# Forget-gate row of the fox scores: fp32 product replaced by one stacked high/low float32r product

A Trainium2 kernel in raw Bass, reviewed for correctness before it was run.

## The reference

~~~python
import math
import jax, jax.numpy as jnp
from jax import lax
import numpy as np
D_MODEL = 1024
BATCH = 1
SEQ = 256
DEPTH = 2
CHUNK = 64
Q_BLOCK = 128
HEAD_DIM = 64
N_HEADS_DIFF = 4
N_HEADS_SB = 4
N_HEADS_FOX = 4
DIFF_VDIM = 2 * HEAD_DIM
WIDTH_DIFF = N_HEADS_DIFF * DIFF_VDIM
WIDTH_SB = N_HEADS_SB * HEAD_DIM
WIDTH_FOX = N_HEADS_FOX * HEAD_DIM
N_BRANCH = 3
ROPE_THETA = 10000.0
N_EXPERTS = 8
TOP_K = 2
D_FF = 3584
ALPHA = (2 * DEPTH) ** 0.25
BETA = (8 * DEPTH) ** -0.25
N_DENSE = (DEPTH + 1) // 2
N_MOE = DEPTH // 2
SPLIT_SIZES = (
    N_HEADS_DIFF * 2 * HEAD_DIM,
    N_HEADS_DIFF * 2 * HEAD_DIM,
    WIDTH_DIFF,
    WIDTH_SB, WIDTH_SB, WIDTH_SB,
    WIDTH_FOX, WIDTH_FOX, WIDTH_FOX,
    N_HEADS_FOX,
    N_BRANCH * D_MODEL,
)
N_IN = sum(SPLIT_SIZES)
kernel_name = "hybrid_diff_stickbreak_fox_moe_deepnorm"
def layer_norm(x, g, b, eps=1e-5):
    xf = x.astype(jnp.float32)
    mu = jnp.mean(xf, axis=-1, keepdims=True)
    var = jnp.mean(jnp.square(xf - mu), axis=-1, keepdims=True)
    y = (xf - mu) * lax.rsqrt(var + eps) * g.astype(jnp.float32) + b.astype(jnp.float32)
    return y.astype(x.dtype)
def rms_norm(x, g, eps=1e-6):
    xf = x.astype(jnp.float32)
    y = xf * lax.rsqrt(jnp.mean(jnp.square(xf), axis=-1, keepdims=True) + eps) * g.astype(jnp.float32)
    return y.astype(x.dtype)
def rope(x, pos):
    half = x.shape[-1] // 2
    inv = ROPE_THETA ** (-jnp.arange(half, dtype=jnp.float32) / half)
    ang = pos[:, None] * inv[None, :]
    cos, sin = jnp.cos(ang), jnp.sin(ang)
    xf = x.astype(jnp.float32)
    x1, x2 = xf[..., :half], xf[..., half:]
    return jnp.concatenate([x1 * cos - x2 * sin, x2 * cos + x1 * sin], axis=-1).astype(x.dtype)
def _heads(t, n_heads, d):
    B, S, _ = t.shape
    return t.reshape(B, S, n_heads, d).transpose(0, 2, 1, 3)
def _merge_heads(o):
    B, H, S, d = o.shape
    return o.transpose(0, 2, 1, 3).reshape(B, S, H * d)
def _q_blocks(q):
    B, H, S, d = q.shape
    return q.reshape(B, H, S // Q_BLOCK, Q_BLOCK, d).transpose(2, 0, 1, 3, 4)
def _from_blocks(o):
    n, B, H, QB, d = o.shape
    return o.transpose(1, 2, 0, 3, 4).reshape(B, H, n * QB, d)
def diff_attention(q, k, v, lam):
    B, H, _, S, d = q.shape
    n_blk = S // Q_BLOCK
    k_chunk = jnp.arange(S) // CHUNK
    q_blk = q.reshape(B, H, 2, n_blk, Q_BLOCK, d).transpose(3, 0, 1, 2, 4, 5)
    scale = d ** -0.5
    def body(args):
        qb, i = args
        q_chunk = (i * Q_BLOCK + jnp.arange(Q_BLOCK)) // CHUNK
        mask = k_chunk[None, :] <= q_chunk[:, None]
        s = jnp.einsum('bhmqd,bhmkd->bhmqk', qb, k).astype(jnp.float32) * scale
        p = jax.nn.softmax(jnp.where(mask, s, -jnp.inf), axis=-1)
        w = p[:, :, 0] - lam * p[:, :, 1]
        return jnp.einsum('bhqk,bhkv->bhqv', w.astype(v.dtype), v)
    o = lax.map(body, (q_blk, jnp.arange(n_blk)))
    return o.transpose(1, 2, 0, 3, 4).reshape(B, H, S, v.shape[-1])
def stick_breaking_attention(q, k, v):
    B, H, S, d = q.shape
    n_blk = S // Q_BLOCK
    k_pos = jnp.arange(S)
    scale = d ** -0.5
    def body(args):
        qb, i = args
        q_pos = i * Q_BLOCK + jnp.arange(Q_BLOCK)
        mask = k_pos[None, :] < q_pos[:, None]
        z = jnp.einsum('bhqd,bhkd->bhqk', qb, k).astype(jnp.float32) * scale
        u = jnp.where(mask, jax.nn.softplus(z), 0.0)
        suffix = lax.cumsum(u, axis=u.ndim - 1, reverse=True) - u
        log_a = -jax.nn.softplus(-z) - suffix
        a = jnp.where(mask, jnp.exp(jnp.where(mask, log_a, -jnp.inf)), 0.0)
        return jnp.einsum('bhqk,bhkd->bhqd', a.astype(v.dtype), v)
    return _from_blocks(lax.map(body, (_q_blocks(q), jnp.arange(n_blk))))
def forgetting_attention(q, k, v, log_f):
    B, H, S, d = q.shape
    n_blk = S // Q_BLOCK
    k_pos = jnp.arange(S)
    scale = d ** -0.5
    F = jnp.cumsum(log_f, axis=-1)
    F_blk = F.reshape(B, H, n_blk, Q_BLOCK).transpose(2, 0, 1, 3)
    def body(args):
        qb, fq, i = args
        q_pos = i * Q_BLOCK + jnp.arange(Q_BLOCK)
        mask = k_pos[None, :] <= q_pos[:, None]
        s = jnp.einsum('bhqd,bhkd->bhqk', qb, k).astype(jnp.float32) * scale
        s = s + fq[..., :, None] - F[:, :, None, :]
        p = jax.nn.softmax(jnp.where(mask, s, -jnp.inf), axis=-1)
        return jnp.einsum('bhqk,bhkd->bhqd', p.astype(v.dtype), v)
    return _from_blocks(lax.map(body, (_q_blocks(q), F_blk, jnp.arange(n_blk))))
def token_mixers(h, layer, w_in, b_forget, lam_q1, lam_k1, lam_q2, lam_k2, diff_norm_g,
                 w_up_diff, w_up_sb, w_up_fox, w_out):
    B, S, D = h.shape
    pos = jnp.arange(S, dtype=jnp.float32)
    proj = h @ w_in
    offsets = [int(c) for c in np.cumsum(SPLIT_SIZES)[:-1]]
    (dq, dk, dv, sq, sk, sv, fq, fk, fv, f_logit, g_logit) = jnp.split(proj, offsets, axis=-1)
    dq = rope(dq.reshape(B, S, N_HEADS_DIFF, 2, HEAD_DIM).transpose(0, 2, 3, 1, 4), pos)
    dk = rope(dk.reshape(B, S, N_HEADS_DIFF, 2, HEAD_DIM).transpose(0, 2, 3, 1, 4), pos)
    lam_init = 0.8 - 0.6 * math.exp(-0.3 * layer)
    f32 = jnp.float32
    lam = (jnp.exp(jnp.sum(lam_q1.astype(f32) * lam_k1.astype(f32)))
           - jnp.exp(jnp.sum(lam_q2.astype(f32) * lam_k2.astype(f32))) + lam_init)
    o_diff = diff_attention(dq, dk, _heads(dv, N_HEADS_DIFF, DIFF_VDIM), lam)
    o_diff = _merge_heads(rms_norm(o_diff, diff_norm_g) * (1.0 - lam_init))
    o_sb = _merge_heads(stick_breaking_attention(
        _heads(sq, N_HEADS_SB, HEAD_DIM), _heads(sk, N_HEADS_SB, HEAD_DIM),
        _heads(sv, N_HEADS_SB, HEAD_DIM)))
    log_f = jax.nn.log_sigmoid(f_logit.astype(f32) + b_forget.astype(f32)).transpose(0, 2, 1)
    o_fox = _merge_heads(forgetting_attention(
        _heads(fq, N_HEADS_FOX, HEAD_DIM), _heads(fk, N_HEADS_FOX, HEAD_DIM),
        _heads(fv, N_HEADS_FOX, HEAD_DIM), log_f))
    gates = jax.nn.sigmoid(g_logit.reshape(B, S, N_BRANCH, D))
    merged = (gates[:, :, 0] * (o_diff @ w_up_diff)
              + gates[:, :, 1] * (o_sb @ w_up_sb)
              + gates[:, :, 2] * (o_fox @ w_up_fox))
    return merged @ w_out
def swiglu(h, w_gate, w_up, w_down):
    return (jax.nn.silu(h @ w_gate) * (h @ w_up)) @ w_down
def moe_ffn(h, w_router, b_router, w_gate, w_up, w_down):
    B, S, D = h.shape
    hf = h.reshape(B * S, D)
    logits = (hf @ w_router).astype(jnp.float32) + b_router.astype(jnp.float32)
    top_v, top_i = lax.top_k(logits, TOP_K)
    top_w = jax.nn.softmax(top_v, axis=-1)
    combine = jnp.sum(jax.nn.one_hot(top_i, N_EXPERTS, dtype=jnp.float32) * top_w[..., None], axis=1)
    combine = combine.astype(h.dtype)
    out = jnp.zeros_like(hf)
    for e in range(N_EXPERTS):
        out = out + combine[:, e:e + 1] * swiglu(hf, w_gate[e], w_up[e], w_down[e])
    return out.reshape(B, S, D)
def setup_inputs(seed: int = 0) -> dict:
    key = jax.random.key(seed)
    ks = jax.random.split(key, 32)
    f32 = jnp.float32
    n = lambda k, shape: jax.random.normal(k, shape, dtype=f32)
    D = D_MODEL
    col_scale = np.concatenate([
        np.full(SPLIT_SIZES[0] + SPLIT_SIZES[1], 1.0, np.float32),
        np.full(SPLIT_SIZES[2], BETA, np.float32),
        np.full(2 * WIDTH_SB, 1.0, np.float32), np.full(WIDTH_SB, BETA, np.float32),
        np.full(2 * WIDTH_FOX, 1.0, np.float32), np.full(WIDTH_FOX, BETA, np.float32),
        np.full(N_HEADS_FOX + N_BRANCH * D, 1.0, np.float32)])
    return {
        "x": n(ks[0], (BATCH, SEQ, D)),
        "ln_in_g": 1.0 + 0.05 * n(ks[1], (D,)),
        "ln_in_b": 0.02 * n(ks[2], (D,)),
        "w_in": n(ks[3], (DEPTH, D, N_IN)) * (D ** -0.5) * jnp.asarray(col_scale),
        "b_forget": 3.0 + 0.5 * n(ks[4], (DEPTH, N_HEADS_FOX)),
        "lam_q1": 0.1 * n(ks[5], (DEPTH, HEAD_DIM)),
        "lam_k1": 0.1 * n(ks[6], (DEPTH, HEAD_DIM)),
        "lam_q2": 0.1 * n(ks[7], (DEPTH, HEAD_DIM)),
        "lam_k2": 0.1 * n(ks[8], (DEPTH, HEAD_DIM)),
        "diff_norm_g": 1.0 + 0.05 * n(ks[9], (DEPTH, DIFF_VDIM)),
        "w_up_diff": n(ks[10], (DEPTH, WIDTH_DIFF, D)) * (WIDTH_DIFF ** -0.5) * BETA,
        "w_up_sb": n(ks[11], (DEPTH, WIDTH_SB, D)) * (WIDTH_SB ** -0.5) * BETA,
        "w_up_fox": n(ks[12], (DEPTH, WIDTH_FOX, D)) * (WIDTH_FOX ** -0.5) * BETA,
        "w_out": n(ks[13], (DEPTH, D, D)) * (D ** -0.5) * BETA,
        "ln_mix_g": 1.0 + 0.05 * n(ks[14], (DEPTH, D)),
        "ln_mix_b": 0.02 * n(ks[15], (DEPTH, D)),
        "ln_ffn_g": 1.0 + 0.05 * n(ks[16], (DEPTH, D)),
        "ln_ffn_b": 0.02 * n(ks[17], (DEPTH, D)),
        "w_gate_dense": n(ks[18], (N_DENSE, D, D_FF)) * (D ** -0.5),
        "w_up_dense": n(ks[19], (N_DENSE, D, D_FF)) * (D ** -0.5) * BETA,
        "w_down_dense": n(ks[20], (N_DENSE, D_FF, D)) * (D_FF ** -0.5) * BETA,
        "w_router": n(ks[21], (N_MOE, D, N_EXPERTS)) * (D ** -0.5),
        "b_router": 0.01 * n(ks[22], (N_MOE, N_EXPERTS)),
        "w_gate_moe": n(ks[23], (N_MOE, N_EXPERTS, D, D_FF)) * (D ** -0.5),
        "w_up_moe": n(ks[24], (N_MOE, N_EXPERTS, D, D_FF)) * (D ** -0.5) * BETA,
        "w_down_moe": n(ks[25], (N_MOE, N_EXPERTS, D_FF, D)) * (D_FF ** -0.5) * BETA,
    }
def reference(x, ln_in_g, ln_in_b, w_in, b_forget, lam_q1, lam_k1, lam_q2, lam_k2,
              diff_norm_g, w_up_diff, w_up_sb, w_up_fox, w_out, ln_mix_g, ln_mix_b,
              ln_ffn_g, ln_ffn_b, w_gate_dense, w_up_dense, w_down_dense, w_router,
              b_router, w_gate_moe, w_up_moe, w_down_moe):
    h = layer_norm(x, ln_in_g, ln_in_b)
    for l in range(DEPTH):
        y = token_mixers(h, l, w_in[l], b_forget[l], lam_q1[l], lam_k1[l], lam_q2[l],
                         lam_k2[l], diff_norm_g[l], w_up_diff[l], w_up_sb[l], w_up_fox[l],
                         w_out[l])
        h = layer_norm(ALPHA * h + y, ln_mix_g[l], ln_mix_b[l])
        if l % 2 == 0:
            j = l // 2
            y = swiglu(h, w_gate_dense[j], w_up_dense[j], w_down_dense[j])
        else:
            j = l // 2
            y = moe_ffn(h, w_router[j], b_router[j], w_gate_moe[j], w_up_moe[j], w_down_moe[j])
        h = layer_norm(ALPHA * h + y, ln_ffn_g[l], ln_ffn_b[l])
    return h
_drawn_inputs = setup_inputs
def setup_inputs(seed=0):
    import zlib
    import numpy as np
    out = dict(_drawn_inputs(seed))
    spreads = {}
    factors = {'b_forget': 63.664,
     'lam_q1': 7.364,
     'lam_k1': 2.983,
     'lam_q2': 5.02,
     'lam_k2': 6.701,
     'diff_norm_g': 8.0,
     'b_router': 23.538,
     'w_up_fox': 2.863}
    for name, (base, spread) in spreads.items():
        noise = np.random.default_rng([zlib.crc32(name.encode()), seed]).standard_normal(out[name].shape)
        drawn = base * np.exp(spread * noise) if base else spread * noise
        out[name] = __import__('jax').numpy.asarray(drawn.astype(out[name].dtype))
    for name, factor in factors.items():
        out[name] = (out[name] * factor).astype(out[name].dtype)
    return out
~~~

## The kernel before

This version passed the check below.

Parts that the change does not touch are left out, as marked.

~~~python
import math
from collections import namedtuple
from contextlib import ExitStack
import numpy as np
import concourse.bass as bass
from concourse import mybir
F32 = mybir.dt.float32
F32R = mybir.dt.float32r
I32 = mybir.dt.int32
ALU = mybir.AluOpType
ACT = mybir.ActivationFunctionType
AX = mybir.AxisListType.X
P = 128
D = 1024
SEQ = 256
DEPTH = 2
TILES = SEQ // P
KT = D // P
CHUNK = 64
HD = 64
N_EXP = 8
D_FF = 3584
FC = D_FF // 512
ALPHA = (2 * DEPTH) ** 0.25
QKV = 3072
NF = 4
NEG = -1e30
LAM_INIT = [0.8 - 0.6 * math.exp(-0.3 * l) for l in range(DEPTH)]
MIX_UNITS, ITEM_UNITS = 36, 42
MIX_BASE = [0, MIX_UNITS + ITEM_UNITS]
DENSE_BASE = MIX_UNITS
MOE_BASE = 2 * MIX_UNITS + ITEM_UNITS
U_F, U_GATE, U_UP, U_OUT = 12, 14, 26, 32
SLOTS_A, SLOTS = 7, 16
FIRST_SLOTS = (10, 11, 2, 3, 4, 5, 8, 9, 12, 13, 16, 17, 20, 21, 6, 7, 0, 1, 14, 15, 18, 19)
IN_CAT, IN_UPPER, IN_ACT = 20, 21, 18
RING = tuple(slot for slot in FIRST_SLOTS if slot < SLOTS)
LOOP_SLOTS = 14
HRING, MOE_HRING = 4, 3
KIND = "SSBSSBSS"
POS_RANK = [0, 7, 1, 6, 5, 2, 4, 3]
FIRST_EXPERT = N_EXP - 1
CAP = {"B": 128, "S": 64}
SEQUENCE = [(kind, position) for position, kind in enumerate(KIND)]
STATIC_ITEMS = len(SEQUENCE) - 1
ITEM_AT = [MOE_BASE + ITEM_UNITS * i for i in range(len(SEQUENCE))]
LOOP_BASE = ITEM_AT[STATIC_ITEMS]
LEVELS = 3
OVER, PLACES = 5, LEVELS * N_EXP
POSITIONS = 8 + OVER
Groups = namedtuple("Groups", "width units gate up down")
WHOLE = Groups([1024, 1024, 1024, 512], [4, 4, 4, 2], [0, 8, 20, 32], [4, 12, 24, 34], [16, 28, 36, 40])
SMALL_MIX = 1920
RT = 824
GROUPS = [("diff", 1), ("sb", 1), ("fox", 1), ("diff", 0), ("sb", 0), ("fox", 0)]
BANK = [2, 2, 4, 2, 4, 2]
Q_BLK = {"diff": 0, "sb": 8, "fox": 12}
K_BLK = {"diff": 4, "sb": 10, "fox": 14}
CAT_OFF = {"diff": 0, "sb": 512, "fox": 768}
FREED_BY = [0, 1, 1, 2, 3, 4]
ROUNDS_BEFORE = [0, 2, 4, 6, 7, 8]
ROUNDS = 9
JOB = [(0, 0, 2), (0, 1, 3), (1, 0, 4), (1, 1, 5)]
HEADS_JOB = [(1, 0, 4), (1, 1, 5), (0, 0, 2), (0, 1, 4)]
MERGED_JOB = [(0, 0, 6), (1, 0, 7), (0, 1, 4), (1, 1, 5)]
LATE_JOB = [(0, 0, 4), (0, 1, 5), (1, 0, 6), (1, 1, 7)]
SCATTER_BANKS = (4, 5, 6, 7)
COLS = {}
N_CONST = 0
for _name, _n in (("ident", P), ("tri", TILES * SEQ), ("iota", P), ("iota64", P), ("iota8", N_EXP),
                  ("lower", N_EXP * N_EXP), ("tie", N_EXP), ("posrank", N_EXP), ("caps", PLACES), ("overj", OVER),
                  ("mfox", 256), ("mdiff", 256), ("msb", 256),
                  ("cos", TILES * HD), ("sin", TILES * HD), ("negsel", NF * P)):
    COLS[_name] = (N_CONST, N_CONST + _n)
    N_CONST += _n
PARAM_LOADS = 6
def mix_words(k):
    if U_F <= k < U_GATE:
        return 4 * NF
    return 1024 if U_UP <= k < U_OUT and (k - U_UP) % 3 else 2048
def constants():
    c = np.zeros((P, N_CONST), np.float32)
    def put(name, value):
        a, b = COLS[name]
        c[:, a:b] = np.broadcast_to(value, (P, b - a))
    p = np.arange(P)
    s = np.arange(SEQ)
    put("ident", np.eye(P))
    put("tri", np.concatenate([(p[:, None] + P * k <= s[None, :]) for k in range(TILES)], 1))
    put("iota", p[None, :] + 1)
    put("iota64", p[None, :] % 64 + 1)
    put("iota8", np.arange(N_EXP)[None, :])
    put("lower", np.tril(np.ones((N_EXP, N_EXP)), -1).reshape(1, -1))
    put("tie", np.array([1e6 if e == FIRST_EXPERT else 7.0 - e for e in range(N_EXP)])[None, :])
    put("posrank", np.array(POS_RANK)[None, :])
    put("caps", np.array([CAP[k] + CAP["S"] * i for i in range(LEVELS) for k in KIND])[None, :])
    put("overj", np.arange(OVER)[None, :])
    q, k = p[:, None] + P, np.arange(SEQ)[None, :]
    put("mfox", np.where(k <= q, 0.0, NEG))
    put("mdiff", np.where(k // CHUNK <= q // CHUNK, 0.0, NEG))
    put("msb", np.where(k < q, 0.0, NEG))
    half = HD // 2
    inv = (np.float32(10000.0) ** (-np.arange(half, dtype=np.float32) / np.float32(half))).astype(np.float32)
    ang = (s.astype(np.float32)[:, None] * inv[None, :]).astype(np.float32)
    cos, sin = np.cos(ang), np.sin(ang)
    put("cos", np.concatenate([np.tile(cos[P * t:P * t + P], (1, 2)) for t in range(TILES)], 1))
    put("sin", np.concatenate([np.concatenate([-sin[P * t:P * t + P], sin[P * t:P * t + P]], 1) for t in range(TILES)], 1))
    put("negsel", np.repeat(-np.eye(P, NF), P, axis=1))
    return c
def mixer_stream(w_in, w_up_diff, w_up_sb, w_up_fox, w_out):
    stream = np.zeros((DEPTH, MIX_UNITS, P, 2048), w_in.dtype)
    def put(k, w, r0, r1, c0, c1):
        part = w[:, r0:r1, c0:c1].reshape(DEPTH, -1, P, c1 - c0).transpose(0, 2, 1, 3)
        stream[:, k, :, 0:mix_words(k)] = part.reshape(DEPTH, P, -1)
    for hk in range(2):
        r = 512 * hk
        for cc in range(6):
            put(2 * cc + hk, w_in, r, r + 512, 512 * cc, 512 * cc + 512)
            put(U_GATE + 2 * cc + hk, w_in, r, r + 512, QKV + NF + 512 * cc, QKV + NF + 512 * cc + 512)
        put(U_F + hk, w_in, r, r + 512, QKV, QKV + NF)
        for cc in range(2):
            put(U_OUT + 2 * hk + cc, w_out, r, r + 512, 512 * cc, 512 * cc + 512)
    for cc in range(2):
        for b, w in enumerate((w_up_diff, w_up_sb, w_up_fox)):
            put(U_UP + 3 * cc + b, w, 0, w.shape[1], 512 * cc, 512 * cc + 512)
    return stream
def item_stream(w_gate, w_up, w_down):
    n = w_gate.shape[0]
    stream = np.empty((n, ITEM_UNITS, P, 2048), w_gate.dtype)
    for f in range(FC):
        k = 6 * f - 2 if f else 0
# ... lines 132 to 156 left out
LAST_PARAMS = slot_of(LOOP_BASE - SLOTS + LOOP_SLOTS)
SLOT_USES = {}
PREVIOUS_IN_SLOT = {}
# ... lines 160 to 163 left out
USES_PER_ITEM = ITEM_UNITS // LOOP_SLOTS
PAIR_USES = {}
for _g in range(MOE_BASE, LOOP_BASE + ITEM_UNITS, 2):
    PAIR_USES[_g] = PAIR_USES[_g + 1] = 1 + sum(slot_of(x) == slot_of(_g) for x in range(MOE_BASE, _g, 2))
SPLIT_UNITS = [g for g in range(LOOP_BASE + ITEM_UNITS)
               if g < MOE_BASE or SEQUENCE[max(i for i, a in enumerate(ITEM_AT) if a <= g)][0] != "S"]
PIECES = 4
IN_PIECES = [0] + [ITEM_AT[i] for i, (_kind, _) in enumerate(SEQUENCE) if _kind == "B"]
SPLIT_INDEX = {_g: _q + (PIECES - 1) * sum(_p <= _g for _p in IN_PIECES) for _q, _g in enumerate(SPLIT_UNITS)}
F_PART = {_b + U_F + _hk: _hk for _b in MIX_BASE for _hk in range(2)}
FULL_UNITS = [g for g in SPLIT_UNITS if g not in F_PART]
FULL_MIX = MOE_BASE - len(F_PART)
HI_SLOT = {_g: _q % HRING if _g < MOE_BASE else (2, 3, 1)[(_q - FULL_MIX) % MOE_HRING]
           for _q, _g in enumerate(FULL_UNITS)}
HI_BEFORE = {_g: ([x for x in FULL_UNITS[:_q] if HI_SLOT[x] == HI_SLOT[_g]] or [None])[-1]
             for _q, _g in enumerate(FULL_UNITS)}
HI_LAST = [max(x for x in FULL_UNITS if x < MOE_BASE and HI_SLOT[x] == s) for s in range(HRING)]
for _g, _hk in F_PART.items():
    HI_BEFORE[_g] = ([x for x in F_PART if x < _g and F_PART[x] == _hk] or [None])[-1]
def build(nc, x, consts, ln_in, w_mix, b_forget, lam_qk, diff_g,
          ln_mix, ln_ffn, w_router, b_router, w_item, out):
    with ExitStack() as ctx:
        cursor = [18 * 1024]
        def at(name, shape, dt, offset):
            return nc.alloc_sbuf_tensor_at(name, shape, dt, offset=offset)
        def size(shape):
            return (int(np.prod(shape[1:])) * 4 + 31) // 32 * 32
        def place(name, shape, dt=F32):
            offset = cursor[0]
            cursor[0] += size(shape)
            return at(name, shape, dt, offset)
        top = 229344 // 64 * 64
# ... lines 196 to 198 left out
        def ring_at(slot):
            return ring_a_at + slot * 8192 if slot <= SLOTS_A else ring_b_at + place_in_b(slot) * 8192
        ring_a_at = cursor[0]
        cursor[0] += SLOTS_A * 8192
        raw_a = at("raw_a", [P, SLOTS_A + 1, 2048], F32, ring_a_at)
        lo_a = at("lo_a", [P, SLOTS_A + 1, 2048], F32R, ring_a_at)
        w_hi_at = cursor[0]
        w_hi = place("w_hi", [P, HRING, 2048], F32R)
        h = place("h", [P, TILES, D])
        act_at = cursor[0]
        act_hi = place("act_hi", [P, KT, SEQ], F32R)
        act_lo = place("act_lo", [P, KT, SEQ], F32R)
        cat_at = cursor[0]
        cat = place("cat", [P, TILES, D])
        small = place("small", [P, 64])
        f_hi = place("f_hi", [P, 2, 4 * NF], F32R)
        cst_at = cursor[0]
        cst = place("cst", [P, N_CONST])
        shared_at = (cst_at + COLS["mfox"][0] * 4 + 31) // 32 * 32
        small_mix = place("small_mix", [P, SMALL_MIX])
        p_at = cursor[0]
        ln_at = p_at
        prob_even = place("prob_even", [P, 2048])
        prob_odd = place("prob_odd", [P, 1024])
        gates_at = top - 56 * 1024
        assert cursor[0] <= gates_at, cursor[0]
        cursor[0] = gates_at
        gates = place("gates", [P, TILES, 3, D])
        sb_tmp = place("sb_tmp", [P, 1024])
        wT = place("wT", [P, 2, 4, P])
        v_sb = place("v_sb", [P, TILES, D])
        qkT_at = cursor[0]
        qkT = place("qkT", [P, 16, SEQ])
        assert cursor[0] <= top, cursor[0]
        q_stage = at("q_stage", [P, 2, TILES, 512], F32, p_at)
        ln_gb = at("ln_gb", [P, 2, D], F32, p_at)
        hd_hi = at("hd_hi", [P, KT, SEQ], F32R, qkT_at)
        hd_lo = at("hd_lo", [P, KT, SEQ], F32R, qkT_at + KT * SEQ * 4)
        cursor[0] = gates_at
        d_sig = place("d_sig", [P, TILES, 512])
        d_hid = place("d_hid", [P, TILES, 512])
        dhid_hi = place("dhid_hi", [P, 2, TILES, 4, P], F32R)
        dhid_lo = place("dhid_lo", [P, 2, TILES, 4, P], F32R)
        assert cursor[0] <= gates_at + TILES * 3 * D * 4
        ln_gb_last = at("ln_gb_last", [P, 2, D], F32, ring_at(LAST_PARAMS))
        raw_x = at("raw_x", [P, 2, 2048], F32, w_hi_at + 2 * 8192)
# ... lines 245 to 248 left out
        lo_b = at("lo_b", [P, SLOTS - SLOTS_A - 1, 2048], F32R, ring_b_at)
        x_rt = at("x_rt", [P, KT, SEQ], F32, act_at)
        cursor[0] = act_at
        x_hi = place("x_hi", [P, KT, P], F32R)
        x_lo = place("x_lo", [P, KT, P], F32R)
        hid_hi = place("hid_hi", [P, KT, P], F32R)
        hid_lo = place("hid_lo", [P, KT, P], F32R)
        cursor[0] = shared_at
        rt = place("rt", [P, RT])
        sig_at = cursor[0]
# ... lines 259 to 282 left out
        def raw_pair(slot):
            if slot >= SLOTS:
                return (raw_act if slot == IN_ACT else raw_x).rearrange("p a n -> p (a n)")
            both = raw_a[:, slot:slot + 2, :] if slot <= SLOTS_A else raw_b[:, place_in_b(slot):place_in_b(slot) + 2, :]
            return both.rearrange("p a n -> p (a n)")
        def w_lo(slot):
            return lo_a[:, slot, :] if slot <= SLOTS_A else lo_b[:, place_in_b(slot), :]
        def w_upper(g):
            return f_hi[:, F_PART[g], :] if g in F_PART else w_hi[:, HI_SLOT[g], :]
        def c(name):
            a, b = COLS[name]
            return cst[:, a:b]
        ident = c("ident")
        iota = c("iota")
        tri = c("tri").rearrange("p (k s) -> p k s", k=TILES)
        used, used_mix = [0], [0]
        sq = sb_tmp[:, 0:512]
        def scratch(n):
            a = used_mix[0]
            used_mix[0] += n
            return small_mix[:, a:a + n]
        def kept(n):
            a = used[0]
            used[0] += n
            return small[:, a:a + n]
        lamq = scratch(DEPTH * 4 * HD).rearrange("p (l m d) -> p l m d", l=DEPTH, m=4)
        diffg = scratch(P)
        bfc = scratch(DEPTH)[0:NF, :]
        diffg2 = scratch(DEPTH * P).rearrange("p (l f) -> p l f", l=DEPTH)
        lam_s = scratch(2)
        lam_e = scratch(2)
        lam = scratch(1)
        lprod = scratch(2 * HD).rearrange("p (m d) -> p m d", m=2)
        neg_lam = scratch(1)
        f_x = scratch(SEQ)[0:NF, :]
        f_l = scratch(SEQ)[0:NF, :]
        f_col = scratch(8).rearrange("p (t m) -> p t m", t=TILES)
        negmax = scratch(8)
        psum_s = scratch(8)
        rsum = scratch(8)
        f_row = scratch(SEQ)[0:NF, :]
        assert used_mix[0] <= SMALL_MIX, used_mix[0]
        b_rt = kept(N_EXP)
        mv = kept(TILES * 2).rearrange("p (t m) -> p t m", t=TILES)
        bst = kept(TILES * 12).rearrange("p (t c m) -> p t c m", t=TILES, c=2)
        rv = kept(4)
        idle = kept(1)
        rr = kept(4)
        rn = kept(4)
        half_sums = kept(TILES * 2)
        minus_mean = kept(TILES)
        spread = kept(TILES)
# ... lines 335 to 371 left out
        itab = ctx.enter_context(nc.sbuf_tensor("itab", [P, 16], I32))
        w_rt = ctx.enter_context(nc.sbuf_tensor("w_rt", [P, KT, N_EXP], F32))
        ps = ctx.enter_context(nc.psum_tensor("ps", [P, 8, 512], F32))
        def sem(name):
            return ctx.enter_context(nc.semaphore(name))
# ... lines 377 to 397 left out
        s_rv = sem("variance_ready")
        s_rr = sem("root_ready")
        s_mn = sem("mean_ready")
        s_sq = sem("squares_summed")
        s_idle = sem("one_ready")
        s_lam = sem("lambda_sums")
        s_lame = sem("lambda_exps")
        s_rope = sem("rope_done")
        s_qev = sem("qkv_copied")
        s_qt = sem("qk_transposed")
        s_qte = sem("qk_copied")
        s_fx = sem("forget_logit")
        s_fln = sem("forget_softplus")
        s_F = sem("forget_sums_turned")
        s_Fr = sem("forget_sums")
        s_Fc = sem("forget_col_copied")
        s_sc = sem("scores_done")
        s_scr = sem("scores_read")
        s_sbl = sem("sb_log_done")
        s_ei = sem("exp_input")
        s_ex = sem("exp_done")
        s_w = sem("weights_ready")
        s_wt = sem("weights_transposed")
        s_wte = sem("weights_copied")
        s_pv = sem("pv_done")
        s_pve = sem("pv_copied")
        s_rms = sem("rms_done")
        s_gl = sem("gate_logits_copied")
        s_sg = sem("gates_done")
        s_gm = sem("branches_gated")
        s_pch = sem("first_branches_added")
# ... lines 429 to 471 left out
        FIRST_BANKS = (4, 5)
        WHOLE_UNIT = (slice(0, 2048),)
        UNIT_PIECES = tuple(slice(2048 // PIECES * piece, 2048 // PIECES * (piece + 1)) for piece in range(PIECES))
        BIG = [k != "S" for k, _ in SEQUENCE]
# ... lines 476 to 540 left out
        def _(sp):
# ... lines 542 to 572 left out
            for k in range(4):
                first_load(k)
            sp.dma_start(cst[:, P:N_CONST], consts[:, P:N_CONST]).then_inc(s_cst, 16)
            for l in range(DEPTH):
                for k in range(0 if l else 4, MIX_UNITS):
# ... lines 578 to 622 left out
        def _(pool):
            pool.wait_ge(s_raw[3], 16)
            pool.dma_start(lamq, lam_qk.rearrange("(o l) m d -> o l m d", o=1).to_broadcast([P, DEPTH, 4, HD])).then_inc(s_par, 16)
            for l in range(DEPTH):
                pool.dma_start(bfc[:, l:l + 1], b_forget[l:l + 1].rearrange("o f -> f o")).then_inc(s_par, 16)
# ... lines 628 to 642 left out
        def _(act):
# ... lines 644 to 680 left out
            def mixer(l):
# ... lines 682 to 740 left out
                def exps(g):
# ... lines 742 to 745 left out
                    if kind == "sb":
                        nc.scalar.activation(buf[:, 0:m * keys], sb_tmp[:, 0:m * keys], ACT.Exp).then_inc(s_ex, 1)
                        return
                    for j in range(m):
# ... lines 750 to 973 left out
        def _(dve):
# ... lines 975 to 979 left out
            def split(g, n=2048):
                slot = slot_of(g)
                dve.wait_ge(s_hi, SPLIT_INDEX[g] + 1)
                nc.vector.tensor_tensor(w_lo(slot)[:, 0:n], raw(slot)[:, 0:n],
                                        w_upper(g)[:, 0:n].bitcast(F32), ALU.subtract).then_inc(s_lo, 1)
            seeds = [0]
            def refine(n, out_ap):
# ... lines 987 to 1073 left out
            def transposed_lo(job, hi, lo, steps=range(4), layout=JOB):
                for step in steps:
# ... lines 1076 to 1078 left out
                    nc.vector.tensor_tensor(lo[part], ps[:, bank, :].rearrange("p (k n) -> p k n", k=4),
                                            hi[part].bitcast(F32), ALU.subtract).then_inc(s_tpl, 1)
            def mixer(l):
                nb = MIX_BASE[l]
# ... lines 1083 to 1111 left out
                dve.wait_ge(s_used, nb + (U_F + 2))
                nc.vector.tensor_scalar(f_x, ps[0:NF, 6, 0:SEQ], bfc[:, l:l + 1], None, ALU.add).then_inc(s_fx, 1)
                dve.wait_ge(s_fln, l + 1)
                link(nc.vector.scalar_tensor_tensor(f_l, f_x, 0.0, f_l, ALU.min, ALU.subtract))
                nc.vector.tensor_tensor_scan(f_row, f_l, f_l, 0.0, ALU.add, ALU.min).then_inc(s_Fr, 1)
                dve.wait_ge(s_lame, l + 1)
                link(nc.vector.tensor_tensor(lam, lam_e[:, 0:1], lam_e[:, 1:2], ALU.subtract))
                link(nc.vector.tensor_scalar(neg_lam, lam, LAM_INIT[l], -1.0, ALU.add, ALU.mult))
                def group_first(g):
# ... lines 1121 to 1160 left out
                    dve.sem_inc(s_scr, 1)
                    link(nc.vector.tensor_reduce(negmax[:, 0:m], b3, AX, ALU.max, negate=True))
                    dve.sem_inc(s_ei, 1)
                def group_last(g):
                    kind, t = GROUPS[g]
                    m, keys = groups_of(kind, t)
                    if kind == "sb":
                        return
                    b3 = prob(g)[:, 0:m * keys].rearrange("p (m k) -> p m k", m=m)
                    dve.wait_ge(s_ex, l * 6 + (g + 1))
                    link(nc.vector.reciprocal(rsum[:, 0:m], psum_s[:, 0:m]))
                    if kind == "diff":
                        link(nc.vector.tensor_scalar(rsum[:, 4:8], rsum[:, 4:8], neg_lam, None, ALU.mult))
                    ins = nc.vector.tensor_tensor(b3, b3, rsum[:, 0:m].unsqueeze(2).to_broadcast([P, m, keys]), ALU.mult)
                    if kind == "diff":
                        link(ins)
# ... lines 1177 to 1180 left out
                    o = cat[:, t, 0:512]
                    o3 = o.rearrange("p (h v) -> p h v", h=4)
                    dve.wait_ge(s_pve, l * 6 + (g + 1))
                    link(nc.vector.tensor_tensor(sq, o, o, ALU.mult))
                    link(nc.vector.tensor_reduce(rv[:, 0:4], sq.rearrange("p (h v) -> p h v", h=4), AX, ALU.add))
                    nc.vector.tensor_scalar(rv[:, 0:4], rv[:, 0:4], 0.25 / P, 0.25e-6, ALU.mult, ALU.add).then_inc(s_rv, 1)
                    if meanwhile:
                        meanwhile()
                    refine(4, rn[:, 0:4])
                    link(nc.vector.tensor_tensor(o3, o3, rn[:, 0:4].unsqueeze(2).to_broadcast([P, 4, P]), ALU.mult))
                    nc.vector.tensor_tensor(o3, o3, diffg.unsqueeze(1).to_broadcast([P, 4, P]), ALU.mult).then_inc(s_rms, 1)
                split(nb + U_GATE + 3)
                group_first(0)
                dve.wait_ge(s_F, l + 1)
                nc.vector.tensor_copy(f_col, ps[:, 7, 0:TILES * NF].rearrange("p (t f) -> p t f", t=TILES)).then_inc(s_Fc, 1)
                group_last(0)
                split(nb + U_GATE + 4)
                for g in range(1, 5):
                    group_first(g)
                    split(nb + U_GATE + 2 * g + 3, words(U_GATE + 2 * g + 3))
                    group_last(g)
                    if g == 4:
                        group_first(5)
                    split(nb + U_GATE + 2 * g + 4, words(U_GATE + 2 * g + 4))
                    if g == 2:
                        rms(0)
                split(nb + U_UP + 1, words(U_UP + 1))
                group_last(5)
                rms(3, lambda: transposed_lo(l * 4 + 1, hd_hi, hd_lo, (0, 1), HEADS_JOB))
                split(nb + U_UP + 2, words(U_UP + 2))
                transposed_lo(l * 4 + 1, hd_hi, hd_lo, (2, 3), HEADS_JOB)
# ... lines 1212 to 1260 left out
            def dense():
# ... lines 1262 to 1273 left out
                def hidden_lo(f):
                    dve.wait_ge(s_dth, f + 1)
                    nc.vector.tensor_tensor(dhid_lo[:, f % 2].rearrange("p t b n -> p t (b n)"), ps[:, 2:4, :],
                                            dhid_hi[:, f % 2].rearrange("p t b n -> p t (b n)").bitcast(F32), ALU.subtract).then_inc(s_dtl, 1)
                splits(3, 4)
                gate_silu(0)
# ... lines 1280 to 1302 left out
            def copy_down_lo(it):
                for half in range(2):
                    cols = slice(512 * half, 512 * half + 512)
                    dve.wait_ge(s_dA, it.n * 2 + (half + 1))
                    nc.vector.tensor_tensor(d_lo[:, cols], ps[:, 4 + half, :], d_hi[:, cols].bitcast(F32), ALU.subtract).then_inc(s_dV, 1)
            def add_item(n, col):
                dve.wait_ge(s_res, 1)
# ... lines 1310 to 1315 left out
            def tokens_lo(n, banks):
                for b in range(2):
                    dve.wait_ge(s_xh, n * 2 + (b + 1))
                    nc.vector.tensor_tensor(x_lo[:, 4 * b:4 * b + 4, :], ps[:, banks[b], :].rearrange("p (k n) -> p k n", k=4),
                                            x_hi[:, 4 * b:4 * b + 4, :].bitcast(F32), ALU.subtract).then_inc(s_xl, 1)
            def gather_matrix(col, big):
                for t in range(TILES):
# ... lines 1323 to 1328 left out
            def item(it, before=None, split_from=0, lists=None):
                def splits(first, last, of=it):
                    for k in range(first, last + 1):
# ... lines 1332 to 1335 left out
                        for piece, cols in enumerate(parts):
                            dve.wait_ge(s_hi, of.split(k) + 2 - len(parts) + piece)
                            nc.vector.tensor_tensor(w_lo(slot)[:, cols], raw(slot)[:, cols], w_hi[:, of.hi_slot(k), cols].bitcast(F32),
                                                    ALU.subtract).then_inc(s_lo, 1)
                def gate_silu(g):
                    dve.wait_ge(s_sig, it.n * 4 + (g + 1))
# ... lines 1342 to 1357 left out
                def hidden_lo(g):
                    if it.big:
                        n = it.of.width[g] // P
                        dve.wait_ge(s_th, it.n * 4 + (g + 1))
                        nc.vector.tensor_tensor(hid_lo[:, 0:n, :].rearrange("p b n -> p (b n)"),
                                                sums(6, n * P),
                                                hid_hi[:, 0:n, :].rearrange("p b n -> p (b n)").bitcast(F32), ALU.subtract).then_inc(s_tl, 1)
                ahead = [5, 6, 8, 10, 11, 14, 15, 16, 18, 19, 22, 26, 30, 34, 36, 38, 41]
                def splits_to(m):
# ... lines 1367 to 1405 left out
                splits_to(11)
                gate_silu(2)
                splits_to(12)
                hidden(2)
                splits_to(13)
                hidden_lo(2)
                splits_to(14)
                gate_silu(3)
                splits_to(15)
                hidden(3)
                splits_to(16)
                hidden_lo(3)
                if it.x_big():
                    tokens_lo(it.n + 1, it.next_banks())
                    splits(0, 2, it.next_split())
            nc.vector.memset(tiny, 0.25e-5)
            nc.vector.memset(idle, 1.0).then_inc(s_idle, 1)
            def first_split(piece):
                cols = slice(512 * piece, 512 * piece + 512)
                dve.wait_ge(s_hi, piece + 1)
                nc.vector.tensor_tensor(w_lo(slot_of(0))[:, cols], raw(slot_of(0))[:, cols],
                                        w_upper(0)[:, cols].bitcast(F32), ALU.subtract).then_inc(s_lo, 1)
            def first_normalise(t):
                halves = [slice(0, 512), slice(512, 1024)]
                for cols in halves:
                    ins = nc.vector.scalar_tensor_tensor(h[:, t, cols], h[:, t, cols], mv[:, t, 0:1], ln_gb[:, 0, cols],
                                                         ALU.subtract, ALU.mult)
                link(ins)
                for cols in halves:
                    nc.vector.scalar_tensor_tensor(h[:, t, cols], h[:, t, cols], rn[:, t:t + 1], ln_gb[:, 1, cols],
                                                   ALU.mult, ALU.add).then_inc(s_h, 1)
# ... lines 1437 to 1444 left out
            first_normalise(0)
            transposed_lo(0, act_hi, act_lo, (0,))
            first_split(0)
            first_split(1)
            transposed_lo(0, act_hi, act_lo, (1,))
            first_split(2)
            first_split(3)
            first_normalise(1)
            transposed_lo(0, act_hi, act_lo, (2,))
            split(1)
            transposed_lo(0, act_hi, act_lo, (3,))
            dve.wait_ge(s_h, norm_done(0, TILES - 1, 1))
            dve.sem_inc(s_lnd, 1)
            split(2)
            dve.wait_ge(s_cst, 16)
            mixer(0)
            dense()
            mixer(1)
            nc.vector.memset(tab, 0.0)
            nc.vector.tensor_copy(vals[:, 4, :], c("iota8"))
            e16 = [P, TILES, N_EXP]
            e88 = [P, N_EXP, N_EXP]
            e288 = [P, TILES, N_EXP, N_EXP]
            def wide(a):
                return a.to_broadcast(e16)
            dve.wait_ge(s_lg, 1)
            link(nc.vector.tensor_tensor(logits, ps[:, 0:TILES, 0:N_EXP], b_rt.unsqueeze(1).to_broadcast(e16), ALU.add))
            other, own = logits.unsqueeze(2).to_broadcast(e288), logits.unsqueeze(3).to_broadcast(e288)
            lower = c("lower").rearrange("p (a b) -> p a b", a=N_EXP).unsqueeze(1).to_broadcast(e288)
            nc.vector.tensor_tensor(pair_gt, other, own, ALU.is_gt)
            link(nc.vector.tensor_tensor(pair_eq, other, own, ALU.is_equal))
# ... lines 1476 to 1480 left out
            link(nc.vector.tensor_scalar(oh1, ahead, 0.0, None, ALU.is_equal))
            link(nc.vector.tensor_tensor(oh2, sel, oh1, ALU.subtract))
            link(nc.vector.tensor_tensor(ahead, oh2, oh1, ALU.subtract))
            link(nc.vector.tensor_tensor(ahead, ahead, logits, ALU.mult))
            nc.vector.tensor_reduce(dd.rearrange("p t e -> p (t e)"), ahead, AX, ALU.add).then_inc(s_rd, 1)
            dve.wait_ge(s_rk, 1)
            link(nc.vector.tensor_tensor(rkm, ps[:, 6, 0:TILES * N_EXP].rearrange("p (t e) -> p t e", t=TILES), sel, ALU.mult))
            gather_matrix(lambda t: rkm[:, t, FIRST_EXPERT:FIRST_EXPERT + 1], False)
            link(nc.vector.tensor_copy(cnt, ps[:, 7, 0:N_EXP]))
            def positions():
# ... lines 1491 to 1580 left out
        def _(pe):
            def product(dst, xh, xl, wh, wl, start, stop):
                nc.tensor.matmul(dst, xh, wh, start=start, stop=False)
                nc.tensor.matmul(dst, xh, wl, start=False, stop=False)
# ... lines 1585 to 1630 left out
            def very_first_units():
# ... lines 1632 to 1642 left out
                pe.wait_ge(s_tpl, 3)
                unit_tile(0, 1, 1, range(0, 4), 512, act_hi, act_lo, True, False).then_inc(s_used, 1)
                pe.wait_ge(s_lo, SPLIT_INDEX[1] + 1)
                unit_tile(1, 0, 0, range(4, 8), 512, act_hi, act_lo, False, True)
                pe.wait_ge(s_tpl, 4)
                unit_tile(1, 1, 1, range(4, 8), 512, act_hi, act_lo, False, True).then_inc(s_used, 1)
            def mixer(l):
                nb = MIX_BASE[l]
# ... lines 1651 to 1696 left out
                for hk in range(2):
                    g = nb + U_F + hk
                    pe.wait_ge(s_lo, SPLIT_INDEX[g] + 1)
                    wh, wl = parts(g)
                    for j in range(4):
                        kt = 4 * hk + j
                        ins = product(ps[0:NF, 6, 0:SEQ], wh[:, NF * j:NF * j + NF], wl[:, NF * j:NF * j + NF],
                                      act_hi[:, kt, :], act_lo[:, kt, :], kt == 0, kt == KT - 1)
                    ins.then_inc(s_used, 1)
                def scores(g):
                    kind, t = GROUPS[g]
                    m, keys = groups_of(kind, t)
                    if g == 0:
                        pe.wait_ge(s_qte, l * 2 + 2)
                        pe.wait_ge(s_qev, l * 4 + 4)
                    else:
                        pe.wait_ge(s_scr, l * 6 + FREED_BY[g])
                    if kind == "fox" and g == 2:
                        pe.wait_ge(s_Fr, l + 1)
                    z = scores_of(g)
                    def dst(j):
                        pos = place_of(g, j)
                        o = pos % (m // 2) * keys
                        return z[:, pos // (m // 2), o:o + keys]
                    for blk in range(m // 2):
                        for j in (2 * blk, 2 * blk + 1):
                            r = HD * (j % 2)
                            q = qkT[r:r + HD, Q_BLK[kind] + blk, t * P:t * P + P]
                            k = qkT[r:r + HD, K_BLK[kind] + blk, 0:keys]
                            ins = nc.tensor.matmul(dst(j), q, k, start=True, stop=kind != "fox")
                        if kind == "fox":
                            for j in (2 * blk, 2 * blk + 1):
                                a = COLS["negsel"][0] + j * P
                                ins = nc.tensor.matmul(dst(j), cst[0:NF, a:a + P], f_row[:, 0:keys], start=False, stop=True)
                    ins.then_inc(s_sc, 1)
                def turn_weights(g):
                    kind, t = GROUPS[g]
                    m, keys = groups_of(kind, t)
                    buf = prob(g)
                    if kind == "sb":
                        pe.wait_ge(s_ex, l * 6 + (g + 1))
                    else:
                        pe.wait_ge(s_w, l * 4 + {0: 1, 2: 2, 3: 3, 5: 4}[g])
                    if g == 0:
                        pe.wait_ge(s_Fc, l + 1)
                    else:
                        pe.wait_ge(s_pve, l * 6 + (g if t else g - 1))
                    for r in range(t + 1):
                        for hh in range(4):
                            o = (hh if kind == "diff" else place_of(g, hh)) * keys + r * P
                            ins = nc.tensor.transpose(ps[:, turned_bank(g, r), hh * P:hh * P + P], buf[:, o:o + P], ident)
                        ins.then_inc(s_wt, 1)
                def heads(g):
                    kind, t = GROUPS[g]
                    pe.wait_ge(s_wte, l * ROUNDS + (ROUNDS_BEFORE[g] + t + 1))
                    width = P if kind == "diff" else HD
                    for hh in range(4):
                        for r in range(t + 1):
                            v0 = CAT_OFF[kind] + hh * width
                            ins = nc.tensor.matmul(ps[:, heads_bank(g), hh * width:(hh + 1) * width],
                                                   wT[:, turned_bank(g, r) - 6, hh, :],
                                                   v_sb[:, r, v0:v0 + width], start=(r == 0), stop=(r == t))
# ... lines 1759 to 1764 left out
                gate_unit(0, 1)
                pe.wait_ge(s_Fr, l + 1)
                for t in range(TILES):
                    ins = nc.tensor.transpose(ps[:, 7, NF * t:NF * t + NF], f_row[:, t * P:t * P + P], ident[0:NF, 0:NF])
                ins.then_inc(s_F, 1)
                keep_warm(6, 6)
# ... lines 1771 to 1828 left out
                transposes(lambda t, half: pe.wait_ge(s_mrg, l * 4 + 4), cat, (2, 3), MERGED_JOB)
                unit_tile(g, 1, 3, range(0, 4), 512, act_hi, act_lo, True, False).then_inc(s_used, 1)
                pe.wait_ge(s_tpl, l * 16 + 12)
                for t in range(TILES):
# ... lines 1833 to 1905 left out
            def scatter(n):
                pe.wait_ge(s_sTe, n + 1)
                pe.wait_ge(s_dV, n * 2 + 2)
                for q, bank in enumerate(SCATTER_BANKS):
                    t, half = q // 2, q % 2
                    cols = slice(512 * half, 512 * half + 512)
                    nc.tensor.matmul(ps[:, bank, :], scat[:, t, :], d_hi[:, cols], start=True, stop=False)
                    nc.tensor.matmul(ps[:, bank, :], scat[:, t, :], d_lo[:, cols], start=False, stop=True).then_inc(s_cb, 1)
            def item(it, before=None):
                def project(g, first, bank, second_half=None):
# ... lines 1916 to 2057 left out
            for q, bank in enumerate(SCATTER_BANKS):
# ... lines 2059 to 2061 left out
                nc.tensor.matmul(ps[:, bank, :], scat[:, t, :].bitcast(F32), d_end[:, 512 * half:512 * half + 512],
                                 start=True, stop=True).then_inc(s_cb, 1)
def kernel(**inputs):
    import numpy as _np
# ... lines 2066 to 2087 left out
    for name, value in sent.items():
        value = _np.ascontiguousarray(value)
        arrays[f"in_{name}"] = value
        args.append(nc.dram_tensor(f"in_{name}", value.shape, _mybir.dt.from_np(value.dtype), kind="ExternalInput").ap())
    args.append(nc.dram_tensor("out_h", (1, SEQ, D), F32, kind="ExternalOutput").ap())
# ... lines 2093 to 2096 left out
~~~

## The change

The forgetting attention adds −F[k] to each score through a selector matmul, which so far ran in fp32 with a contraction of four rows. The change splits F into a float32r high part on partitions 0–3 and a float32r remainder on partitions 32–35. The selector gains a second diagonal, so one float32r matmul over 36 rows adds both parts. The pair reuses the columns of the softplus scratch, the rows between the parts are zeroed once, and a new semaphore tells the tensor engine when the pair is ready.

~~~diff
--- before.py
+++ after.py
@@ -23,8 +23,9 @@
 FC = D_FF // 512
 ALPHA = (2 * DEPTH) ** 0.25
 QKV = 3072
 NF = 4
+LO_ROW = 32
 NEG = -1e30
 LAM_INIT = [0.8 - 0.6 * math.exp(-0.3 * l) for l in range(DEPTH)]
 MIX_UNITS, ITEM_UNITS = 36, 42
 MIX_BASE = [0, MIX_UNITS + ITEM_UNITS]
@@ -69,9 +70,9 @@
 N_CONST = 0
 for _name, _n in (("ident", P), ("tri", TILES * SEQ), ("iota", P), ("iota64", P), ("iota8", N_EXP),
                   ("lower", N_EXP * N_EXP), ("tie", N_EXP), ("posrank", N_EXP), ("caps", PLACES), ("overj", OVER),
                   ("mfox", 256), ("mdiff", 256), ("msb", 256),
-                  ("cos", TILES * HD), ("sin", TILES * HD), ("negsel", NF * P)):
+                  ("cos", TILES * HD), ("sin", TILES * HD), ("align", 3), ("negsel", NF * P)):
     COLS[_name] = (N_CONST, N_CONST + _n)
     N_CONST += _n
 PARAM_LOADS = 6
 def mix_words(k):
@@ -104,9 +105,10 @@
     ang = (s.astype(np.float32)[:, None] * inv[None, :]).astype(np.float32)
     cos, sin = np.cos(ang), np.sin(ang)
     put("cos", np.concatenate([np.tile(cos[P * t:P * t + P], (1, 2)) for t in range(TILES)], 1))
     put("sin", np.concatenate([np.concatenate([-sin[P * t:P * t + P], sin[P * t:P * t + P]], 1) for t in range(TILES)], 1))
-    put("negsel", np.repeat(-np.eye(P, NF), P, axis=1))
+    both = np.eye(P, NF) + np.eye(P, NF, -LO_ROW)
+    put("negsel", np.repeat(-both, P, axis=1))
     return c
 def mixer_stream(w_in, w_up_diff, w_up_sb, w_up_fox, w_out):
     stream = np.zeros((DEPTH, MIX_UNITS, P, 2048), w_in.dtype)
     def put(k, w, r0, r1, c0, c1):
@@ -214,8 +216,9 @@
         f_hi = place("f_hi", [P, 2, 4 * NF], F32R)
         cst_at = cursor[0]
         cst = place("cst", [P, N_CONST])
         shared_at = (cst_at + COLS["mfox"][0] * 4 + 31) // 32 * 32
+        small_mix_at = cursor[0]
         small_mix = place("small_mix", [P, SMALL_MIX])
         p_at = cursor[0]
         ln_at = p_at
         prob_even = place("prob_even", [P, 2048])
@@ -314,9 +317,11 @@
         lam = scratch(1)
         lprod = scratch(2 * HD).rearrange("p (m d) -> p m d", m=2)
         neg_lam = scratch(1)
         f_x = scratch(SEQ)[0:NF, :]
+        f_pair = at("f_pair", [P, SEQ], F32R, small_mix_at + used_mix[0] * 4)
         f_l = scratch(SEQ)[0:NF, :]
+        negsel = at("negsel", [P, NF * P], F32R, cst_at + COLS["negsel"][0] * 4)
         f_col = scratch(8).rearrange("p (t m) -> p t m", t=TILES)
         negmax = scratch(8)
         psum_s = scratch(8)
         rsum = scratch(8)
@@ -409,8 +414,9 @@
         s_fx = sem("forget_logit")
         s_fln = sem("forget_softplus")
         s_F = sem("forget_sums_turned")
         s_Fr = sem("forget_sums")
+        s_Fp = sem("forget_sums_in_parts")
         s_Fc = sem("forget_col_copied")
         s_sc = sem("scores_done")
         s_scr = sem("scores_read")
         s_sbl = sem("sb_log_done")
@@ -1192,8 +1198,10 @@
                 split(nb + U_GATE + 3)
                 group_first(0)
                 dve.wait_ge(s_F, l + 1)
                 nc.vector.tensor_copy(f_col, ps[:, 7, 0:TILES * NF].rearrange("p (t f) -> p t f", t=TILES)).then_inc(s_Fc, 1)
+                link(nc.vector.tensor_copy(f_pair[0:NF, :], f_row))
+                nc.vector.tensor_tensor(f_pair[LO_ROW:LO_ROW + NF, :], f_row, f_pair[0:NF, :].bitcast(F32), ALU.subtract).then_inc(s_Fp, 1)
                 group_last(0)
                 split(nb + U_GATE + 4)
                 for g in range(1, 5):
                     group_first(g)
@@ -1417,8 +1425,9 @@
                 hidden_lo(3)
                 if it.x_big():
                     tokens_lo(it.n + 1, it.next_banks())
                     splits(0, 2, it.next_split())
+            nc.vector.memset(f_pair[0:2 * LO_ROW, :].bitcast(F32), 0.0)
             nc.vector.memset(tiny, 0.25e-5)
             nc.vector.memset(idle, 1.0).then_inc(s_idle, 1)
             def first_split(piece):
                 cols = slice(512 * piece, 512 * piece + 512)
@@ -1456,8 +1465,9 @@
             dve.wait_ge(s_h, norm_done(0, TILES - 1, 1))
             dve.sem_inc(s_lnd, 1)
             split(2)
             dve.wait_ge(s_cst, 16)
+            nc.vector.tensor_copy(negsel[0:2 * LO_ROW, :], c("negsel")[0:2 * LO_ROW, :])
             mixer(0)
             dense()
             mixer(1)
             nc.vector.memset(tab, 0.0)
@@ -1711,9 +1721,9 @@
                         pe.wait_ge(s_qev, l * 4 + 4)
                     else:
                         pe.wait_ge(s_scr, l * 6 + FREED_BY[g])
                     if kind == "fox" and g == 2:
-                        pe.wait_ge(s_Fr, l + 1)
+                        pe.wait_ge(s_Fp, l + 1)
                     z = scores_of(g)
                     def dst(j):
                         pos = place_of(g, j)
                         o = pos % (m // 2) * keys
@@ -1725,10 +1735,10 @@
                             k = qkT[r:r + HD, K_BLK[kind] + blk, 0:keys]
                             ins = nc.tensor.matmul(dst(j), q, k, start=True, stop=kind != "fox")
                         if kind == "fox":
                             for j in (2 * blk, 2 * blk + 1):
-                                a = COLS["negsel"][0] + j * P
-                                ins = nc.tensor.matmul(dst(j), cst[0:NF, a:a + P], f_row[:, 0:keys], start=False, stop=True)
+                                ins = nc.tensor.matmul(dst(j), negsel[0:LO_ROW + NF, j * P:j * P + P], f_pair[0:LO_ROW + NF, 0:keys],
+                                                       start=False, stop=True)
                     ins.then_inc(s_sc, 1)
                 def turn_weights(g):
                     kind, t = GROUPS[g]
                     m, keys = groups_of(kind, t)
~~~

## The check

The check is the build for the chip, then a run in the instruction-level simulator with its race detector on. The run must end, and the outputs must be finite and agree with the reference within bounds. The ways it can end:

A. it passes
B. a data race: two accesses to the same memory (SBUF, PSUM or DRAM) that nothing orders, a PSUM bank conflict among them
C. a semaphore race: a wait that different increments can meet, or an increment or clear that is not ordered with a wait and can change what the wait sees
D. deadlock or hang: instructions wait on each other for ever, whether the build finds the cycle, the simulator stops, or the run times out
E. NaN or inf turns up in an output or on the way
F. wrong values: finite, but they differ from the reference by more than the check allows
G. a read of memory that was never written or still holds another tile's data, or an access out of bounds
H. the build refuses the kernel: no space, an operand or instruction that the hardware rules do not allow, or a check of the builder such as low-precision accumulation
I. the chip stops the program with an error

## The review, before the run

**Uninitialised rows.** This is the first risk, because the matmul reads `f_pair[0:LO_ROW + NF, 0:keys]`, which is rows 0–35. Rows 0–3 and 32–35 are written in every layer. Rows 4–31 come only from `nc.vector.memset(f_pair[0:2 * LO_ROW, :].bitcast(F32), 0.0)`.
- `f_l` shares these columns but is cut to `[0:NF, :]`, so the softplus and its DVE update leave rows 4–31 zero for both layers.
- No other `scratch` call returns these columns. The MoE overlay from `shared_at` is, in the code shown, only written after `mixer(1)`.

**Layout.**
- Scratch before `f_l` adds up to 1288 words. The byte offset is 5152 = 161·32, and `f_pair` covers exactly `f_l`'s 256 columns.
- `negsel` now starts at column 2040, byte 8160 = 255·32. The padded size of `cst` stays 10208 bytes (2549 words rounded up before, 2552 words now), so nothing after it moves.
- `np.eye(P, NF, -LO_ROW)` puts ones at rows 32–35, matching the low rows. All other selector rows are zero, and `align` is zero as well.

**Selector rounding.** The in-place `tensor_copy(negsel[0:2 * LO_ROW, :], ...)` follows `dve.wait_ge(s_cst, 16)`. The values 0 and −1 are exact. PE sees it through `s_Fp`, which a much later instruction on the same engine raises.

**Same-engine order.**
- The scan writes `f_row`, and the two linked lambda operations come after it. The scan has therefore finished before `f_row` is copied and before `f_l`'s bytes are overwritten.
- The high copy is itself linked before the subtraction reads it.
- Both inputs of the subtraction start at partition 0. Only the output starts at 32, a quadrant boundary.

**Reuse across layers.** PE's last read of the pair in layer 0 is `scores(5)`, which raises `s_sc`. DVE consumes group 5's scores before layer 1. It then raises `s_fx`, and ACT writes `f_l` only after that. The layer 1 writes to the pair are ordered by the same chain.

**Semaphore counts.** `s_Fp` rises once per layer, and `pe.wait_ge(s_Fp, l + 1)` asks for 1 and then 2. `s_Fr` still guards the transposes of `f_row`.

**Deadlock.** DVE raises `s_Fp` only after `dve.wait_ge(s_F, l + 1)`, so PE must issue the `f_row` transposes before `scores(2)`.
- `FREED_BY[2]` is 1, so `scores(2)` must already wait for DVE to read group 0.
- The transposes sit directly after `gate_unit(0, 1)`, in the time that read takes. The later calls are hidden, but this order is by far the likeliest.
- `s_Fp` precedes `group_last(0)`, so `turn_weights(0)` forms no cycle with it.

**PSUM.** The destination, the start and stop flags and the order after the q·k products are unchanged. The row tile grows from 4 to 36 rows at base 0 and is still disjoint from rows 64–127. It adds no row-tile overlap that the passing version lacked. The widths of 128 and 256 fit a bank.

**Numerics.** High plus remainder keeps nearly all of fp32. With `b_forget` scaled by 63.664, the logits sit near 190, so `log_sigmoid` underflows and F is essentially zero in this check. Rounding cannot move the result. Only a NaN in the padding could, and the memset closes that.

**Least trust.** The memset writes the float32r operand through an fp32 view. If the build insists that every producer of a float32r matmul operand rounds to float32r, this fp32 writer could be refused. The copy of an already exact `negsel` hints that its author respects such a rule. Zero is exact in either format, and nothing shown says a memset is rejected. A float32r contraction of 36 rows and one more semaphore are smaller build risks.

Chances: A 70%, B 4%, C 1%, D 6%, E 1%, F 3%, G 3%, H 11%, I 1%.

Forecast: A.

## The result

The version failed with a data race.

~~~text
PsumBankConflict: PSUM bank conflict (core 0): PE WRITE(ps) and the earlier PE WRITE(ps) both use PSUM bank 5, partitions 0-31, and nothing orders them: the earlier instruction is PE instruction #636 and engine PE is only synchronized with PE instructions through #576. PSUM collision: two Tensor Engine matmuls from different row tiles (stationary operands at SBUF partitions 64 and 0, tiling mode 64x128) write the same PSUM bank quadrant (partitions 0-127 and 0-127) without ordering. The PE array runs different row tiles of one tiling mode concurrently; on trn2 this is NRT error 1004 (PSUM_COLLISION) at 4 or more fp32 columns per matmul and silently wrong sums at 1-2 columns. Order the two with a semaphore wait, or put them on different banks. (neuron-cc's scheduler fences such pairs, in a pass concourse does not run; Tile serializes the accesses to each PSUM bank.)
Prior Instruction I-5175 :  PE Matmult out=[dt.float32@ps_set+2560:[[4096, 128], [1, 256]]] in=[dt.float32@qkT_66_set+265728:[[4096, 64], [1, 256]], dt.float32@qkT_66_set+265344:[[4096, 64], [1, 128]]] start_tensor_calc=True stop_tensor_calc=False tile_size=(64, 128) tile_position=(64, 0) 
Current Instruction I-5177 :  PE Matmult out=[dt.float32@ps_set+2560:[[4096, 128], [1, 256]]] in=[dt.float32r@f_pair_98_set:[[256, 36], [1, 256]], dt.float32r@negsel_99_set+128:[[512, 36], [1, 128]]] start_tensor_calc=False stop_tensor_calc=True tile_size=(64, 128) tile_position=(0, 0) 
~~~

## The repair

A later version passed the same check. Against the failing version:

~~~diff
--- before.py
+++ after.py
@@ -18,19 +18,19 @@
 KT = D // P
 CHUNK = 64
 HD = 64
 N_EXP = 8
 D_FF = 3584
 FC = D_FF // 512
 ALPHA = (2 * DEPTH) ** 0.25
 QKV = 3072
 NF = 4
-LO_ROW = 32
+LO_ROW = 96
 NEG = -1e30
 LAM_INIT = [0.8 - 0.6 * math.exp(-0.3 * l) for l in range(DEPTH)]
 MIX_UNITS, ITEM_UNITS = 36, 42
 MIX_BASE = [0, MIX_UNITS + ITEM_UNITS]
 DENSE_BASE = MIX_UNITS
 MOE_BASE = 2 * MIX_UNITS + ITEM_UNITS
 U_F, U_GATE, U_UP, U_OUT = 12, 14, 26, 32
 SLOTS_A, SLOTS = 7, 16
 FIRST_SLOTS = (10, 11, 2, 3, 4, 5, 8, 9, 12, 13, 16, 17, 20, 21, 6, 7, 0, 1, 14, 15, 18, 19)
@@ -1420,19 +1420,19 @@
                 splits_to(14)
                 gate_silu(3)
                 splits_to(15)
                 hidden(3)
                 splits_to(16)
                 hidden_lo(3)
                 if it.x_big():
                     tokens_lo(it.n + 1, it.next_banks())
                     splits(0, 2, it.next_split())
-            nc.vector.memset(f_pair[0:2 * LO_ROW, :].bitcast(F32), 0.0)
+            nc.vector.memset(f_pair[:].bitcast(F32), 0.0)
             nc.vector.memset(tiny, 0.25e-5)
             nc.vector.memset(idle, 1.0).then_inc(s_idle, 1)
             def first_split(piece):
                 cols = slice(512 * piece, 512 * piece + 512)
                 dve.wait_ge(s_hi, piece + 1)
                 nc.vector.tensor_tensor(w_lo(slot_of(0))[:, cols], raw(slot_of(0))[:, cols],
                                         w_upper(0)[:, cols].bitcast(F32), ALU.subtract).then_inc(s_lo, 1)
             def first_normalise(t):
                 halves = [slice(0, 512), slice(512, 1024)]
@@ -1460,19 +1460,19 @@
             first_split(3)
             first_normalise(1)
             transposed_lo(0, act_hi, act_lo, (2,))
             split(1)
             transposed_lo(0, act_hi, act_lo, (3,))
             dve.wait_ge(s_h, norm_done(0, TILES - 1, 1))
             dve.sem_inc(s_lnd, 1)
             split(2)
             dve.wait_ge(s_cst, 16)
-            nc.vector.tensor_copy(negsel[0:2 * LO_ROW, :], c("negsel")[0:2 * LO_ROW, :])
+            nc.vector.tensor_copy(negsel[:, :], c("negsel"))
             mixer(0)
             dense()
             mixer(1)
             nc.vector.memset(tab, 0.0)
             nc.vector.tensor_copy(vals[:, 4, :], c("iota8"))
             e16 = [P, TILES, N_EXP]
             e88 = [P, N_EXP, N_EXP]
             e288 = [P, TILES, N_EXP, N_EXP]
             def wide(a):
~~~

## Which parts matter

Each of these was run through the same check:

- only the part of the repair at lines 27 to 27 (from `LO_ROW = 32`) of the failing version: was refused by the build ("IndexError: slice (Some(0), Some(192), None) for dimension 0 is out of range [0, 128] for [128, 256] /   line 2103, in kernel: build(nc, *args) /   line 979, in build: @block.vector")
- only the part of the repair at lines 1429 to 1429 (from `nc.vector.memset(f_pair[0:2 * LO_ROW, :].bitcast(F32), 0.0)`) of the failing version: failed with a data race, as before
- only the part of the repair at lines 1469 to 1469 (from `nc.vector.tensor_copy(negsel[0:2 * LO_ROW, :], c("negsel")[0:2 * LO_RO`) of the failing version: failed with a data race, as before
- the repair without its part at lines 27 to 27 (from `LO_ROW = 32`) of the failing version: failed with a data race, as before
- the repair without its part at lines 1429 to 1429 (from `nc.vector.memset(f_pair[0:2 * LO_ROW, :].bitcast(F32), 0.0)`) of the failing version: was refused by the build ("IndexError: slice (Some(0), Some(192), None) for dimension 0 is out of range [0, 128] for [128, 256] /   line 2103, in kernel: build(nc, *args) /   line 979, in build: @block.vector")
- the repair without its part at lines 1469 to 1469 (from `nc.vector.tensor_copy(negsel[0:2 * LO_ROW, :], c("negsel")[0:2 * LO_RO`) of the failing version: was refused by the build ("IndexError: slice (Some(0), Some(192), None) for dimension 0 is out of range [0, 128] for [128, 512] /   line 2103, in kernel: build(nc, *args) /   line 979, in build: @block.vector")

## Why

**The conflicting pair.** For one fox block, `scores(g)` issues four matmuls with no wait between them: the two q·k products, then the two forget products. The q·k product takes its rows from `r = HD * (j % 2)`, so an odd `j` starts at SBUF partition 64 with 64 rows. The forget product then accumulates into the same `dst(j)`, but its operands start at partition 0 for every `j`.

The message names this pair for `j = 1`.
- I-5175 reads `qkT` at 265344 and 265728. Subtracting 64·4096 leaves 3200 = 12·256 + 128 and 3584 = 14·256. These are the fox query block 12 at `t = 1` and key block 14, on rows 64–127.
- I-5177 reads `negsel` at +128, which is `j * P` for `j = 1`.
- Both write `ps` at 2560 = 5·512, the start of bank 5, 256 columns wide. Of the fox groups only `g = 2` has `t = 1`.

**Why it conflicts now.** The changed product contracts over `LO_ROW + NF` = 36 rows, which no longer fit a 32-row tile. The tool prints `tile_size=(64, 128) tile_position=(0, 0)` for it, and `tile_size=(64, 128) tile_position=(64, 0)` for the q·k product. These are two different row tiles of one tiling mode. The array may run them at the same time, so issue order does not order their writes to bank 5. No semaphore does either: PE is synchronized with its own work only through #576, and the earlier write is #636.

For an even `j`, both products use the row tile at 0, so this clash does not arise there.

**Why the version before passed.** The forget product had `NF` = 4 rows. That would be a 32-row tile, a different mode from the 64-row q·k products. No message prints its tile size, so this is inferred from the tile sizes the array offers and from the earlier pass.

**The repair.** `LO_ROW = 96` makes the contraction 100 rows. That needs the full 128-row tile, which is no longer a sibling of the 64-row tiles and spans both of them. This line is the one that acts on the fault. Without it, the other two lines together still fail with a data race as before, and so does each of them alone.

The other two lines make the new constant buildable. `2 * LO_ROW` becomes 192, beyond the 128 partitions, and the build refuses either slice that is left with an `IndexError`. The wider memset also zeroes rows 4–95, which the longer contraction now reads. The wider copy gives every selector row it uses.

By the tool's own rule, the two are no longer different row tiles of one mode. The operation is still two products into one bank in program order, now in modes that the tool does not treat as running together.

**Not settled.** The tool reported one pair. By the code, the product of `j = 1` and the q·k of `j = 3` could also meet in one bank (hidden `place_of` decides), and group 5 repeats the pattern. None of these was reported. A semaphore wait between the two products, or separate banks whose sums are added afterwards, would also follow the message's advice; neither was run.

## On a chip

It would do harm on trn2: the PSUM page of the Trainium skill records that two TensorE writes from different row tiles of one tiling mode into one bank and quadrant were measured to raise error 1004 at four or more fp32 columns. Here each product writes 256 columns, and the tool message says the same.

## The review in hindsight

The review forecast A and gave B 4%. The step that went wrong is in its PSUM paragraph: "The row tile grows from 4 to 36 rows at base 0 and is still disjoint from rows 64–127. It adds no row-tile overlap that the passing version lacked."

Disjoint rows were taken as safety, but for two writes into one bank they are the danger: disjoint row tiles of one mode can run at the same time. The review also compared raw row counts and did not round them to tile sizes. Four rows fit a 32-row tile, while 36 rows need the 64-row tile, which is the size that the q·k products already use.

The printed code shows the pair. `r = HD * (j % 2)` puts odd heads at partition 64, `negsel[0:LO_ROW + NF, ...]` starts at 0, both calls write `dst(j)`, and no wait stands between them. The hidden `place_of` does not matter for this pair, since the same `dst(j)` serves both calls.

The review's other checks, such as the zero rows, the semaphore counts and the float32r memset that it trusted least, did not fail: the memset through the fp32 view also stands in the version that passed.

## What to carry to other kernels

When a change alters the number of contraction rows or the start partition of a matmul, round the rows up to the tile size (32, 64 or 128) and note the row tile's position. Then list every other matmul that writes the same PSUM bank and quadrant with no wait or drain between: two different row tiles of one tiling mode (both numbers of `tile_size` the same) are unordered there, even on one engine and in program order. Accumulating into a bank is no protection, and disjoint SBUF rows make the clash possible rather than prevent it.
